# Reordering the seven block products of the layer-1 second MLP matmul, with their weight feed order and the final-chunk epilogue

A Trainium2 kernel in Tile, reviewed for correctness before it was run.

## The reference

~~~python
import jax, jax.numpy as jnp
from jax import lax
import numpy as np
D_MODEL = 1024
BATCH = 1
SEQ = 512
DEPTH = 2
GRID_W = 64
CTX_LEN = 256
FOUR_GROUPS = 4
FOUR_GC = D_MODEL // 8
FOUR_WIDTH = FOUR_GROUPS * FOUR_GC
NA_HEADS = 8
NA_HEAD_DIM = D_MODEL // 16
NA_WIDTH = NA_HEADS * NA_HEAD_DIM
NA_WIN_ROWS = 8
NA_WIN_COLS = 16
POOL_SIZES = (2, 4, 8, 16)
POOL_GC = D_MODEL // len(POOL_SIZES)
MLP_HIDDEN = 4 * D_MODEL
N_MOD = 6
RMS_EPS = 1e-6
N_EVEN = (DEPTH + 1) // 2
N_ODD = DEPTH // 2
kernel_name = "hybrid_fnet_natten_pool_dit_block"
def rms_norm(x, g):
    xf = x.astype(jnp.float32)
    y = xf * lax.rsqrt(jnp.mean(xf * xf, axis=-1, keepdims=True) + RMS_EPS)
    return (y * g.astype(jnp.float32)).astype(x.dtype)
def modulate(xn, shift, scale):
    return xn * (1.0 + scale) + shift
def sq_relu_mlp(u, w1, w2):
    a = jnp.maximum(u @ w1, 0.0)
    return (a * a) @ w2
def fourier_mix(f, w_four):
    B, N, _ = f.shape
    fg = f.reshape(B, N, FOUR_GROUPS, FOUR_GC).transpose(0, 2, 1, 3)
    mixed = jnp.fft.fft2(fg.astype(jnp.float32), norm="ortho").real.astype(f.dtype)
    out = jnp.einsum('bgnc,gcd->bngd', mixed, w_four)
    return out.reshape(B, N, FOUR_WIDTH)
def neighbourhood_attention(q, k, v, k_ctx, v_ctx, rpb):
    B, N, H, dh = q.shape
    rows = N // GRID_W
    wr = min(NA_WIN_ROWS, rows)
    def to_grid(a):
        return a.reshape(B, rows, GRID_W, H, dh).transpose(0, 3, 1, 2, 4)
    qg, kg, vg = to_grid(q), to_grid(k), to_grid(v)
    r = jnp.arange(rows)
    row_start = jnp.clip(r - wr // 2, 0, rows - wr)
    row_idx = row_start[:, None] + jnp.arange(wr)[None, :]
    kb = kg[:, :, row_idx]
    vb = vg[:, :, row_idx]
    cidx = jnp.arange(GRID_W)
    col_start = jnp.clip(cidx - NA_WIN_COLS // 2, 0, GRID_W - NA_WIN_COLS)
    col_mask = (cidx[None, :] >= col_start[:, None]) & (cidx[None, :] < col_start[:, None] + NA_WIN_COLS)
    dr = row_idx - r[:, None] + (NA_WIN_ROWS - 1)
    dc = jnp.clip(cidx[None, :] - cidx[:, None] + (NA_WIN_COLS - 1), 0, 2 * NA_WIN_COLS - 2)
    bias = rpb[:, dr[:, None, :, None], dc[None, :, None, :]]
    scale = dh ** -0.5
    s_win = jnp.einsum('bhrqd,bhrjkd->bhrqjk', qg, kb).astype(jnp.float32) * scale + bias.astype(jnp.float32)
    s_win = jnp.where(col_mask[:, None, :], s_win, -jnp.inf)
    s_win = s_win.reshape(B, H, rows, GRID_W, wr * GRID_W)
    s_ctx = jnp.einsum('bhrqd,blhd->bhrql', qg, k_ctx).astype(jnp.float32) * scale
    p = jax.nn.softmax(jnp.concatenate([s_win, s_ctx], axis=-1), axis=-1)
    p_win = p[..., :wr * GRID_W].reshape(B, H, rows, GRID_W, wr, GRID_W).astype(v.dtype)
    p_ctx = p[..., wr * GRID_W:].astype(v.dtype)
    o = jnp.einsum('bhrqjk,bhrjkd->bhrqd', p_win, vb) + jnp.einsum('bhrql,blhd->bhrqd', p_ctx, v_ctx)
    return o.transpose(0, 2, 3, 1, 4).reshape(B, N, H * dh)
def context_attention(qc, kc, vc):
    B, L, H, dh = qc.shape
    s = jnp.einsum('blhd,bmhd->bhlm', qc, kc).astype(jnp.float32) * (dh ** -0.5)
    p = jax.nn.softmax(s, axis=-1).astype(vc.dtype)
    return jnp.einsum('bhlm,bmhd->blhd', p, vc).reshape(B, L, H * dh)
def split_heads(a):
    return a.reshape(a.shape[0], a.shape[1], NA_HEADS, NA_HEAD_DIM)
def even_mixer(u, uc, w_in, w_four, q_g, k_g, rpb, w_out, update_ctx):
    p = u @ w_in
    f, q, k, v = jnp.split(p, [FOUR_WIDTH, FOUR_WIDTH + NA_WIDTH, FOUR_WIDTH + 2 * NA_WIDTH], axis=-1)
    q = rms_norm(split_heads(q), q_g)
    k = rms_norm(split_heads(k), k_g)
    v = split_heads(v)
    kvc = uc @ w_in[:, FOUR_WIDTH + NA_WIDTH:]
    kc, vc = jnp.split(kvc, [NA_WIDTH], axis=-1)
    kc = rms_norm(split_heads(kc), k_g)
    vc = split_heads(vc)
    o_four = fourier_mix(f, w_four)
    o_na = neighbourhood_attention(q, k, v, kc, vc, rpb)
    y = jnp.concatenate([o_four, o_na], axis=-1) @ w_out
    if not update_ctx:
        return y, None
    fc, qc = jnp.split(uc @ w_in[:, :FOUR_WIDTH + NA_WIDTH], [FOUR_WIDTH], axis=-1)
    qc = rms_norm(split_heads(qc), q_g)
    yc = jnp.concatenate([fourier_mix(fc, w_four), context_attention(qc, kc, vc)], axis=-1) @ w_out
    return y, yc
def multiscale_pool(u):
    N = u.shape[1]
    uf = u.astype(jnp.float32)
    zeros = jnp.zeros((uf.shape[0], 1, uf.shape[2]), jnp.float32)
    cs = jnp.concatenate([zeros, jnp.cumsum(uf, axis=1)], axis=1)
    t = jnp.arange(N)
    outs = []
    for gi, w in enumerate(POOL_SIZES):
        sl = slice(gi * POOL_GC, (gi + 1) * POOL_GC)
        lo = jnp.clip(t - w // 2, 0, N)
        hi = jnp.clip(t + w - w // 2, 0, N)
        csg = cs[..., sl]
        s = jnp.take(csg, hi, axis=1) - jnp.take(csg, lo, axis=1)
        cnt = (hi - lo).astype(jnp.float32)[None, :, None]
        outs.append(s / cnt - uf[..., sl])
    return jnp.concatenate(outs, axis=-1).astype(u.dtype)
def pool_mixer(u, w_pool, pool_scale):
    B, N, _ = u.shape
    pooled = multiscale_pool(u).reshape(B, N, len(POOL_SIZES), POOL_GC)
    y = jnp.einsum('bngc,gcd->bngd', pooled, w_pool).reshape(B, N, D_MODEL)
    return y * pool_scale
def setup_inputs(seed: int = 0) -> dict:
    key = jax.random.key(seed)
    ks = jax.random.split(key, 20)
    f32 = jnp.float32
    n = lambda k, s: jax.random.normal(k, s, f32)
    return {
        "x": n(ks[0], (BATCH, SEQ, D_MODEL)),
        "c": n(ks[1], (BATCH, D_MODEL)),
        "ctx": n(ks[2], (BATCH, CTX_LEN, D_MODEL)),
        "c_ctx": n(ks[3], (D_MODEL,)),
        "w_mod": n(ks[4], (DEPTH, D_MODEL, N_MOD * D_MODEL)) * D_MODEL ** -0.5,
        "b_mod": n(ks[5], (DEPTH, N_MOD * D_MODEL)) * 0.02,
        "norm1_g": 1.0 + 0.02 * n(ks[6], (DEPTH, D_MODEL)),
        "norm2_g": 1.0 + 0.02 * n(ks[7], (DEPTH, D_MODEL)),
        "w_in_even": n(ks[8], (N_EVEN, D_MODEL, FOUR_WIDTH + 3 * NA_WIDTH)) * D_MODEL ** -0.5,
        "w_four": n(ks[9], (N_EVEN, FOUR_GROUPS, FOUR_GC, FOUR_GC)) * FOUR_GC ** -0.5,
        "q_norm_g": 1.0 + 0.02 * n(ks[10], (N_EVEN, NA_HEAD_DIM)),
        "k_norm_g": 1.0 + 0.02 * n(ks[11], (N_EVEN, NA_HEAD_DIM)),
        "rpb": 0.1 * n(ks[12], (N_EVEN, NA_HEADS, 2 * NA_WIN_ROWS - 1, 2 * NA_WIN_COLS - 1)),
        "w_out_even": n(ks[13], (N_EVEN, FOUR_WIDTH + NA_WIDTH, D_MODEL)) * (FOUR_WIDTH + NA_WIDTH) ** -0.5,
        "w_pool": n(ks[14], (N_ODD, len(POOL_SIZES), POOL_GC, POOL_GC)) * POOL_GC ** -0.5,
        "pool_scale": 1.0 + 0.1 * n(ks[15], (N_ODD, D_MODEL)),
        "w_mlp1": n(ks[16], (DEPTH, D_MODEL, MLP_HIDDEN)) * D_MODEL ** -0.5,
        "w_mlp2": n(ks[17], (DEPTH, MLP_HIDDEN, D_MODEL)) * MLP_HIDDEN ** -0.5,
    }
def reference(x, c, ctx, c_ctx, w_mod, b_mod, norm1_g, norm2_g, w_in_even, w_four, q_norm_g, k_norm_g,
              rpb, w_out_even, w_pool, pool_scale, w_mlp1, w_mlp2):
    h, hc = x, ctx
    sc = jax.nn.silu(c)
    scc = jax.nn.silu(c_ctx)
    for l in range(DEPTH):
        update_ctx = any(j % 2 == 0 for j in range(l + 1, DEPTH))
        need_ctx_in = (l % 2 == 0) or update_ctx
        mod = (sc @ w_mod[l] + b_mod[l])[:, None, :]
        sh1, sc1, g1, sh2, sc2, g2 = jnp.split(mod, N_MOD, axis=-1)
        u = modulate(rms_norm(h, norm1_g[l]), sh1, sc1)
        if need_ctx_in:
            mod_c = scc @ w_mod[l] + b_mod[l]
            csh1, csc1, cg1, csh2, csc2, cg2 = jnp.split(mod_c, N_MOD, axis=-1)
            uc = modulate(rms_norm(hc, norm1_g[l]), csh1, csc1)
        if l % 2 == 0:
            e = l // 2
            y, yc = even_mixer(u, uc, w_in_even[e], w_four[e], q_norm_g[e], k_norm_g[e], rpb[e],
                               w_out_even[e], update_ctx)
        else:
            o = l // 2
            y = pool_mixer(u, w_pool[o], pool_scale[o])
            yc = pool_mixer(uc, w_pool[o], pool_scale[o]) if update_ctx else None
        h = h + g1 * y
        h = h + g2 * sq_relu_mlp(modulate(rms_norm(h, norm2_g[l]), sh2, sc2), w_mlp1[l], w_mlp2[l])
        if update_ctx:
            hc = hc + cg1 * yc
            hc = hc + cg2 * sq_relu_mlp(modulate(rms_norm(hc, norm2_g[l]), csh2, csc2), w_mlp1[l], w_mlp2[l])
    return h
_drawn_inputs = setup_inputs
def setup_inputs(seed=0):
    import zlib
    import numpy as np
    out = dict(_drawn_inputs(seed))
    spreads = {}
    factors = {'norm1_g': 6.137, 'norm2_g': 2.75, 'q_norm_g': 8.0, 'k_norm_g': 8.0, 'rpb': 8.0}
    for name, (base, spread) in spreads.items():
        noise = np.random.default_rng([zlib.crc32(name.encode()), seed]).standard_normal(out[name].shape)
        drawn = base * np.exp(spread * noise) if base else spread * noise
        out[name] = __import__('jax').numpy.asarray(drawn.astype(out[name].dtype))
    for name, factor in factors.items():
        out[name] = (out[name] * factor).astype(out[name].dtype)
    return out
~~~

## The kernel before

This version passed the check below.

Parts that the change does not touch are left out, as marked.

~~~python
from contextlib import ExitStack
import numpy as np
import concourse.bass as bass
import concourse.tile as tile
from concourse import mybir
from concourse._compat import with_exitstack
F32 = mybir.dt.float32
F32R = mybir.dt.float32r
AF = mybir.ActivationFunctionType
ALU = mybir.AluOpType
AX = mybir.AxisListType
PSUM = bass.MemoryType.PSUM
DRAM = bass.MemoryType.DRAM
P = 128
D = 1024
KT = D // P
N = 512
L = 256
H = 8
HALF = 256
EPS = 1e-6
NEG = -1.0e30
C_ID = 0
C_ONE = 128
C_MASK = 256
C_W = 400
BANDS = [(0, 0, 120), (112, 120, 232), (224, 232, 344), (336, 344, 456), (384, 456, 512)]
BAND_W = 288
@with_exitstack
def body(ctx: ExitStack, tc: tile.TileContext, x, c, cx, c_ctx, w_mod, b_mod, norm1_g, norm2_g,
# ... lines 31 to 33 left out
    cp = ctx.enter_context(tc.tile_pool(name="cp", bufs=1))
    tp = ctx.enter_context(tc.tile_pool(name="tp", bufs=4))
    pp = ctx.enter_context(tc.tile_pool(name="pp", bufs=1, space=PSUM))
    dp = ctx.enter_context(tc.tile_pool(name="dp", bufs=1, space=DRAM))
    PB = {"s": 3, "t": 2, "m": 3}
# ... lines 39 to 42 left out
    def small(s, w):
        return cp.tile([P, w], F32, tag=nm("c" + s), name=nm(s))
    def tmp(s, w, bufs=4):
        return tp.tile([P, w], F32, tag=f"{s}{w}", name=nm(s), bufs=bufs)
    def bank(tag, s):
        return pp.tile([P, 512], F32, tag=tag, name=nm(s), bufs=PB[tag])
    class Slots:
        def __init__(self, stack, name, sizes):
            self.p = stack.enter_context(tc.tile_pool(name=name, bufs=1))
            self.sizes = sizes
        def __call__(self, tag, s, dt=F32, shape=(P, 512)):
            return self.p.tile(list(shape), dt, tag=tag, name=nm(s), bufs=self.sizes[tag])
# ... lines 55 to 68 left out
    def split(src, hi, lo, eng=None):
        nc.scalar.copy(hi, src)
        (eng or nc.vector).tensor_tensor(lo, src, hi.bitcast(F32), op=ALU.subtract)
    def mm3(ps, lh, ll, rh, rl, start, stop):
        nc.tensor.matmul(ps, lh, rh, start=start, stop=False)
# ... lines 74 to 76 left out
    hp = ctx.enter_context(tc.tile_pool(name="hp", bufs=1))
    HT = hp.tile([P, KT, N], F32, name="h")
# ... lines 79 to 81 left out
    class Feed:
        def __init__(self, nr):
# ... lines 84 to 86 left out
            self.wait = {"w": [], "m": []}
            self.last, self.gap = 0.0, 2.5
            self.halves, self.ready = [], {}
            self.fin = None
# ... lines 91 to 106 left out
        def load(self, n=None):
            while self.loaded < len(self.items) and (n is None or n > 0):
# ... lines 109 to 136 left out
                if n is not None:
                    n -= 1
        def one(self, kind, auto=True, eng=None):
            if not self.wait[kind]:
                return False
            it = self.wait[kind][0]
            _, key, _, shape, raw, _ = it[0:6]
            if kind == "w":
# ... lines 145 to 156 left out
                def low():
                    (eng or nc.vector).tensor_tensor(lo, raw, hi.bitcast(F32), op=ALU.subtract)
                    if id(it) in self.chain:
                        after = self.chain.pop(id(it))
# ... lines 161 to 172 left out
            else:
# ... lines 174 to 176 left out
                if auto:
                    self.load()
            return True
        def lows(self):
            while self.due:
                self.due.pop(0)[1]()
        def beat(self):
            self.lows()
            for kind in ("w", "m"):
                if not (self.hold and kind == "w") and self.wait[kind] and pe[0] - self.wait[kind][0][5] > 4.0:
                    if kind == "w":
                        self.one("w", eng=self.eng)
                    elif self.wait["m"][0][1][2] == 0 and self.fin:
                        pass
                    elif pe[0] - self.last > (min(self.gap, 2.0) if self.wait["m"][0][1][0:2] == (0, 5) and self.gap < 100 else self.gap):
                        self.one("m")
                        self.last = pe[0]
        def get(self, key):
            while self.lag and key not in self.seen:
# ... lines 196 to 213 left out
        def mac(self, key, w):
            l, v, k = key
            if k == 0:
                if self.fin:
                    self.finish()
                self.acc = tp.tile([P, D], F32, tag="macc", name=nm("macc"), bufs=1)
# ... lines 220 to 225 left out
        def finish(self):
# ... lines 227 to 230 left out
            for g in range(4):
                nc.tensor.matmul(ps[32 * g:32 * g + 32, 0:256], ones[:, 0:32], self.acc[:, 256 * g:256 * g + 256],
                                 start=True, stop=True, tile_position=(0, 32 * g))
            ms = tp.tile([P, 256], F32, tag="ms", name=nm("ms"), bufs=2)
            nc.vector.tensor_copy(ms, ps[:, 0:256])
            later(lambda: self.columns(l, v, ms), 7.0 if l or v == 5 else 1.5)
        def row(self, l, v):
            pss = [bank("t", "pmv") for _ in range(2)]
            for ps, hf in zip(pss, range(2)):
                nc.tensor.matmul(ps, ones, self.acc[:, 512 * hf:512 * hf + 512], start=True, stop=True)
            r = tp.tile([P, D], F32, tag="macc", name=nm("mrow"), bufs=1)
            nc.sync.dma_start(r, b_mod[l:l + 1, D * v:D * (v + 1)].to_broadcast([P, D]))
# ... lines 243 to 261 left out
    W = Feed(5)
    W.pool(ctx, "wx", 5)
    O = Slots(ctx, "ox", {"o": 10})
    mix = ctx.enter_context(ExitStack())
    A = Slots(mix, "ax", {"a": 22})
    ph1 = mix.enter_context(ExitStack())
    B = Slots(ph1, "bx", {"b": 27, "ft": 1})
# ... lines 269 to 301 left out
    kc = cp.tile([P, C_W], F32, name="kc")
# ... lines 303 to 352 left out
    def nat_squares(tiles):
        n = len(tiles)
        ss = tp.tile([P, 2, n], F32, tag=f"ssn{n}", name=nm("ssn"), bufs=1)
# ... lines 356 to 388 left out
    md = [cp.tile([P, 2, 2, 2], F32, name=f"md{j}") for j in range(4)]
# ... lines 390 to 395 left out
    def mod_out(ps):
        ms = tp.tile([P, 256], F32, tag="ms", name=nm("ms"), bufs=2)
# ... lines 398 to 423 left out
    def make_u(k):
# ... lines 425 to 427 left out
        nc.vector.tensor_scalar(to_tiles(u), from_grid(nt[k]), sc, sh, op0=ALU.mult, op1=ALU.add)
        nc.vector.tensor_tensor(ul[k], u, uh[k].bitcast(F32), op=ALU.subtract)
    def u_mm(ps, piece, k, t):
        hi, lo = piece
# ... lines 432 to 531 left out
    def stacked(ps, r, t):
# ... lines 533 to 535 left out
        for a in range(2):
            s = O("o", "ks", F32R, (P, 4, 2, 64))
            src = heads(kn)[:, 4 * a:4 * a + 4, :]
            nc.scalar.copy(s[:, :, 0, :], src)
            nc.gpsimd.tensor_tensor(s[:, :, 1, :], src, s[:, :, 0, :].bitcast(F32), op=ALU.subtract)
            res.append(s)
        return res
# ... lines 543 to 586 left out
    def uc_b(k2):
        ucl[k2] = B("b", "ucl", F32R, (P, 2, L))
        nc.vector.tensor_tensor(ucl[k2], ucs[k2], uch[k2].bitcast(F32), op=ALU.subtract)
    V = [A("a", "V") for _ in range(4)]
    def context(i):
# ... lines 592 to 629 left out
    dtab = dp.tile([8, 16, 15, 48], F32, name="dtab")
# ... lines 631 to 662 left out
    def channel_tables():
        for dst, e in ((ag, 0), (bg, 1)):
            ps = bank("s", "pab")
            nc.tensor.matmul(ps, ftab[5][:, e * P:(e + 1) * P], w4, start=True, stop=True)
            if e:
                nc.vector.tensor_copy(dst, ps)
# ... lines 669 to 671 left out
    def fold(g, ps):
# ... lines 673 to 677 left out
        nc.vector.tensor_copy(fe[:, 0:257:256], f[:, 0:257:256])
        nc.vector.tensor_tensor(fo[:, 1:256], f[:, 1:256], f[:, 511:256:-1], op=ALU.subtract)
        later(lambda: channels(g, fe, fo), 3.5)
    def channels(g, fe, fo):
        pe_, po = bank("s", "pfe"), bank("s", "pfo")
        for s in range(3):
            nc.tensor.matmul(pe_[:, s * P:(s + 1) * P], fe[:, s * P:(s + 1) * P], ag[:, g * P:(g + 1) * P], start=True, stop=True)
        for s in range(2):
            nc.tensor.matmul(po[:, s * P:(s + 1) * P], fo[:, s * P:(s + 1) * P], bg[:, g * P:(g + 1) * P], start=True, stop=True)
        fa, fs = B("b", "fa"), B("b", "fs")
        nc.scalar.copy(fa[:, 0:384], pe_[:, 0:384])
        nc.scalar.copy(fs[:, 0:256], po[:, 0:256])
        later(lambda: positions(g, fa, fs), 2.0)
    def positions(g, fa, fs):
# ... lines 692 to 697 left out
        nc.scalar.copy(os_[:, 0:257], pO[:, 0:257])
        nc.vector.tensor_tensor(xo[:, 0:257], pE[:, 0:257], os_[:, 0:257], op=ALU.subtract)
        nc.vector.tensor_tensor(xo[:, 511:256:-1], pE[:, 1:256], os_[:, 1:256], op=ALU.add)
        xoh[g], xol[g] = O("o", "xoh", F32R), O("o", "xol", F32R)
# ... lines 702 to 752 left out
    WIN = [(0, 256), (0, 384), (128, 512), (256, 512)]
# ... lines 754 to 803 left out
    C = Slots(mix, "cx", {"q": 6, "qd": 1, "tb": 1, "t1": 2, "t2": 2, "pw": 6, "pc": 3, "pt": 6, "pu": 6, "ov": 1})
# ... lines 805 to 820 left out
    def q_low(h, ps):
        ql[h] = C("q", "ql", F32R)
        nc.vector.scalar_tensor_tensor(ql[h], ps, qk, qh[h].bitcast(F32), op0=ALU.mult, op1=ALU.subtract)
    def score_mm(ps, h, i, keys):
        qs = slice(i * P, (i + 1) * P)
        nc.tensor.matmul(ps, qh[h][:, qs], keys, start=True, stop=False)
        nc.tensor.matmul(ps, ql[h][:, qs], keys, start=False, stop=True)
        pe[0] += 2 * ps.shape[-1] / 2400.0
    def scores(h, a, what):
# ... lines 830 to 901 left out
    def sums(p):
        pr = bank("t", "prl")
        for i in range(4):
            for hd in range(2):
                nc.tensor.matmul(pr[64 * hd:64 * hd + 64, i * P:(i + 1) * P],
                                 st[2 * p + hd][2][:, i:i + 1].to_broadcast([P, 64]), ident, start=True, stop=True,
                                 tile_position=(0, 64 * hd))
        return pr
    def finish(p, pr):
# ... lines 911 to 918 left out
        def fourth():
            nc.vector.tensor_tensor(grid(aol[p]), o.rearrange("p (i r c) -> p r i c", i=4, r=8), grid(aoh[p]).bitcast(F32),
                                    op=ALU.subtract)
        nc.scalar.copy(o, pr)
        return [second, third, fourth]
# ... lines 924 to 941 left out
    plan = ["o . . ooo . o o",
# ... lines 943 to 949 left out
            "p pn n n . n ."]
    W.slow, W.eng = True, nc.gpsimd
    for s in range(H + 1):
        f = plan[s].split()
# ... lines 954 to 993 left out
        fill()
        if not first and len(side) > 2:
            while ahead:
                next_out()
    W.slow, W.eng = False, None
    nc.scalar.activation(warm, eps, AF.Sqrt)
    mix.close()
    M = Slots(ctx, "my", {"v": 12, "a": 6, "x": 3})
    W.pool(ctx, "wy", 3)
    tail = ctx.enter_context(ExitStack())
    Y = Slots(tail, "mz", {"v": 4, "y": 6, "z": 4, "bd": 1})
    W.gap = 1e9
    W.hold = True
    def slot_a(s, dt=F32R):
        turn_a.append(turn_a.pop(0))
        return (O("o", s, dt) if turn_a[-1] else M("a", s, dt))
    turn_a = [1, 0, 1, 1, 0, 1, 0, 1, 1, 0, 1, 0, 1, 1, 0, 1]
    turn_v = [0, 0, 0, 1]
    def slot_v(s, dt=F32R):
        turn_v.append(turn_v.pop(0))
        return (Y if turn_v[-1] else M)("v", s, dt)
    class Norm:
        def __init__(self, c0, l, v, hi, lo, own=(1, 3, 5, 6, 7), tags="y"):
            self.own, self.tags = own, tags
            self.c0, self.l, self.v, self.hi, self.lo = c0, l, v, hi, lo
            self.acc, self.sq, self.late = {}, None, []
            self.k = 0
        def add(self, d, eng=None):
            src = hT[d][:, self.c0:self.c0 + HALF]
            self.sum_up(eng)
            self.sq = Y("y", "sq", shape=(P, HALF))
            nc.scalar.activation(self.sq, src, AF.Square)
        def sum_up(self, eng=None):
            eng = eng or nc.vector
            if self.sq is not None:
                if eng in self.acc:
                    eng.tensor_tensor(self.acc[eng], self.acc[eng], self.sq, op=ALU.add)
                else:
                    self.acc[eng] = self.sq
                self.sq = None
        def sums(self):
            parts = [*self.acc.values(), self.sq]
            ps = bank("t", "pss")
            for j in range(2):
                for t in parts:
                    nc.tensor.matmul(ps[:, j:j + 1], t[:, j * P:(j + 1) * P], ones[:, 0:1], start=(t is parts[0]),
                                     stop=(t is parts[-1]))
            self.r = rstd_cols(ps[:, 0:2], 2, D)
        def spread(self):
            self.pr = rows(self.r, 2)
        def tile(self, n=1):
            for _ in range(n):
                k = self.k
                if k == KT:
                    break
                self.k += 1
                W.need(self.l, self.v)
                W.need(self.l, self.v - 1)
                scale, shift = mv[self.l, self.v], mv[self.l, self.v - 1]
                cs = slice(self.c0, self.c0 + HALF)
                t = Y(self.tags[k % len(self.tags)], "t", shape=(P, HALF))
                nc.vector.scalar_tensor_tensor(t, hT[k][:, cs], scale[:, k:k + 1], self.pr[:, 0:HALF],
                                               op0=ALU.mult, op1=ALU.mult)
                nc.scalar.activation(self.hi[k][:, cs], t, AF.Identity, bias=shift[:, k:k + 1])
                u = None
                if k not in self.own:
                    u = t
                    nc.gpsimd.tensor_tensor(u, t, self.hi[k][:, cs].bitcast(F32), op=ALU.subtract)
                self.late.append((k, t, u))
                self.low(k - 2)
            if self.k == KT:
                self.low(KT)
        def low(self, last):
            cs = slice(self.c0, self.c0 + HALF)
            while self.late and self.late[0][0] <= last:
                k, t, u = self.late.pop(0)
                shift = mv[self.l, self.v - 1][:, k:k + 1]
                if u is None:
                    nc.vector.scalar_tensor_tensor(self.lo[k][:, cs], t, shift, self.hi[k][:, cs].bitcast(F32),
                                                   op0=ALU.add, op1=ALU.subtract)
                else:
                    nc.scalar.activation(self.lo[k][:, cs], u, AF.Identity, bias=shift)
        def step(self, d):
            if d == 0:
                self.sums()
            elif d == 1:
                self.spread()
                self.tile()
            elif d > 1:
                self.tile(2)
    def half_pieces(hf):
        return (0, HALF) if hf == 0 else (HALF, N)
    def new_norm(l, v, hf, pair, **kw):
        return Norm(hf * HALF, l, v, *pair, **kw)
    def w1_items(l):
        w1v = w1[l].rearrange("(k p) n -> p k n", p=P)
        w2v = w2[l].rearrange("(c k p) n -> c p k n", p=P, k=KT)
        for c4 in range(4):
            for q in range(4):
                for e in range(2):
                    c0 = half_columns(c4, q) if l else c4 * 1024 + q * 256
                    yield ("w1", l, c4, q, e), w1v[:, 4 * e:4 * e + 4, c0:c0 + 256], 4, 256, None
            if l:
                yield from block_items(l, c4)
                continue
            for q in range(4):
                for e in range(2):
                    yield ("w2", l, c4, q, e), w2v[c4, :, 4 * e:4 * e + 4, q * 256:(q + 1) * 256], 4, 256, None
    def half_columns(c4, q):
        return 2048 * (q % 2) + 512 * c4 + 256 * (q // 2)
    PRODUCTS = ("11", "T3", "T1", "T2", "21", "22", "T4")
    def block_items(l, c4):
        def src(a, b, q):
            r0 = 2048 * a + 512 * c4 + 256 * q
            return w2[l, r0:r0 + 256, 512 * b:512 * b + 512].rearrange("(k p) n -> p k n", p=P)
        for name in PRODUCTS:
            for q in range(2):
                key = ("w2", l, c4, name, q)
                if name in ("11", "21", "22"):
                    yield key, src(int(name[0]) - 1, int(name[1]) - 1, q), 2, 512, None
                else:
                    parts, role = {"T1": (((0, 0), (0, 1)), (("a", q), True)), "T2": (((1, 1),), (("a", q), True)),
                                   "T4": (((1, 0),), (("a", q), False)),
                                   "T3": (((0, 1), (1, 1)), (("c", q), False))}[name]
                    yield key, [src(a, b, q) for a, b in parts], 2, 512, role
    mods = m0 + m1
    for l in range(2):
        for i, (key, src, a, b, role) in enumerate(w1_items(l)):
            W.w(key, src, a, b, role)
            if l or i >= 2:
                some(mods, 2 if l == 0 and i in (2, 3, 5, 8) else 1)
        if l == 0:
            wpv = w_pool[0].rearrange("g (k p) n -> p (g k) n", p=P)
            for g2 in range(2):
                W.w(("wp", g2), wpv[:, 4 * g2:4 * g2 + 4, :], 4, 256)
    W.load()
    bd = Y("bd", "bd", shape=(P, 4 * BAND_W))
    nc.sync.dma_start(bd, kband)
    pair = ([slot_v("vh") for _ in range(KT)], [slot_v("vl") for _ in range(KT)])
    nA, nB = new_norm(0, 4, 0, pair, tags="yz"), new_norm(0, 4, 1, pair, tags="yz")
    for hf, own, other in ((0, nA, None), (1, nB, nA)):
        c0, c1 = half_pieces(hf)
        for d in range(KT):
            if hf == 0 and d < len(early):
                ps = early[d]
                out_mm(ps, 1, d, (3,), (aoh, aol), c0, c1)
            else:
                ps = bank("m", "pwo")
                out_mm(ps, 1, d, range(4), (aoh, aol), c0, c1)
            if hf and d % 4 == 3:
                for q in range(2):
                    W.done(("o", 1, d // 4, q))
            add_h(d, ps, mv[0, 2], c0, c1)
            own.add(d, hf and d % 3 == 2 and nc.gpsimd)
            if other:
                other.step(d - 1)
            if hf == 0:
                if d in (1, 3, 5):
                    W.one("w", eng=nc.gpsimd)
                elif d in (2, 6):
                    W.one("m")
                tick()
            elif d == 7:
                W.one("w", eng=nc.gpsimd)
    def act(ps, slot):
        a, a2 = M("x", "a"), M("x", "a2")
        th, tl = slot("ah"), slot("al")
        nc.scalar.activation(a, ps, AF.Relu)
        nc.scalar.activation(th, a, AF.Square)
        nc.vector.tensor_tensor(a2, a, a, op=ALU.mult)
        nc.vector.tensor_tensor(tl, a2, th.bitcast(F32), op=ALU.subtract)
        return th, tl
    def mlp(l, v, slot, nB, tile_done, half_done, between=None):
        vh, vl = v
        waiting = []
        def w1_mm(ps, c4, q, m, c0, c1, ks=range(KT)):
            for k in ks:
                hi, lo = W.get(("w1", l, c4, q, k // 4))
                mm3(ps[:, c0:c1], hi[:, k % 4, m * P:(m + 1) * P], lo[:, k % 4, m * P:(m + 1) * P],
                    vh[k][:, c0:c1], vl[k][:, c0:c1], k == 0, k == KT - 1)
                if k % 2 and k < 6 and c1 == N:
                    tick()
        def w2_mm(ps, c4, q, m, ah, c0, c1):
            for k in range(KT):
                hi, lo = W.get(("w2", l, c4, q, k // 4))
                mm3(ps[:, 0:c1 - c0], hi[:, k % 4, m * P:(m + 1) * P], lo[:, k % 4, m * P:(m + 1) * P],
                    ah[k][0][:, c0:c1], ah[k][1][:, c0:c1], k == 0, k == KT - 1)
                if k % 2 and k < 6:
                    tick()
        def free(name, c4, q):
            for e in range(2):
                W.done((name, l, c4, q, e))
        for c4 in range(4):
            ah = []
            first = 0
            if c4 == 0:
                pss = [bank(tg, "pw1") for tg in ("m", "m", "m", "s")]
                for hf in range(2):
                    c0, c1 = half_pieces(hf)
                    if hf == 0:
                        for ks in (range(6), range(6, KT)):
                            for i in range(2):
                                w1_mm(pss[i], c4, 0, i, c0, c1, ks)
                                if between:
                                    between.pop(0)()
                            if ks[0] == 0 and l == 0:
                                nB.sums()
                        if l:
                            nB.sums()
                        w1_mm(pss[2], c4, 1, 0, c0, c1, range(2 * l))
                        nB.spread()
                        nB.tile(2)
                        w1_mm(pss[2], c4, 1, 0, c0, c1, range(2 * l, KT))
                        nB.tile(3)
                        w1_mm(pss[3], c4, 1, 1, c0, c1)
                        nB.tile(3)
                        continue
                    for i in range(4):
                        w1_mm(pss[i], c4, i // 2, i % 2, c0, c1)
                        ah.append(act(pss[i], slot))
                        if i % 2:
# ... lines 1215 to 1291 left out
    def band(zs, bs, d, tag="m"):
# ... lines 1293 to 1295 left out
        for b in bs:
            o0, o1 = BANDS[b][1:]
            at = 288 * g + {0: 0, 4: 232}.get(b, 120)
            nc.tensor.matmul(ps[:, o0 - first:o1 - first], zs[b][:, d * P:(d + 1) * P], bd[:, at:at + o1 - o0],
                             start=True, stop=True)
            pe[0] += 0.22
        return lambda: add_h(d, ps, gate, first, BANDS[bs[-1]][2])
# ... lines 1303 to 1309 left out
    uB.tile(2)
    late[0]()
    uB.tile(KT)
# ... lines 1313 to 1330 left out
    nA.tile(2)
    late[0]()
    for g2 in range(2):
        W.done(("wp", g2))
    last = [band(zs, (3, 4), d, "sst"[d]) for d in range(3)]
    nA.tile(KT)
    added = []
    def add_b(n):
        for _ in range(n):
            d = len(added)
            added.append(d)
            last[d]()
            nB.add(d, d % 3 == 2 and nc.gpsimd)
    def rest(n):
        last.extend([band(zs, (3, 4), len(last) + i, "s") for i in range(n)])
        add_b(n)
    add_b(3)
    W.hold = False
    W.one("w", eng=nc.gpsimd)
    def mlp_blocks(l, v, nB, between):
        vh, vl = v
        A11, S3, A12, A22, S1, S2, S4 = range(7)
        left = {"11": A11, "T3": S3, "21": A12, "T1": S1, "T2": S2, "T4": A22, "22": S4}
        def w1_mm(ps, c4, q, m, c0, c1, ks=range(KT)):
            for k in ks:
# ... lines 1356 to 1369 left out
        def sums(q):
            jj = q // 2
            if q % 2 == 0:
                parts("11", jj)
                tt(S3, A11, S3, ALU.subtract, jj)
                parts("T3", jj)
            else:
                tt(S2, A22, S3, ALU.add, jj)
                tt(S1, S2, A11, ALU.subtract, jj)
                parts("T1", jj)
                tt(S4, S2, A12, ALU.subtract, jj)
        def parts(name, jj):
            hi, lo = M("v", "sh", F32R), M("v", "sl", F32R)
            split(two(left[name], jj), hi, lo)
            sp.setdefault(name, {})[jj] = (hi, lo)
        def product(name, pss, cont, i_first=True, last=None):
            order = ([(i, j) for i in range(2) for j in range(4)] if i_first else
                     [(i, j) for jj in range(2) for i in range(2) for j in (2 * jj, 2 * jj + 1)])
            for i, j in order:
# ... lines 1389 to 1394 left out
                nc.tensor.matmul(ps, lh, rh, start=not go, stop=False, skip_group_check=cont)
                nc.tensor.matmul(ps, lh, rl, start=False, stop=False, skip_group_check=cont)
                nc.tensor.matmul(ps, ll, rh, start=False, stop=j == 3, skip_group_check=cont)
                pe[0] += 3 * 512 / 2400.0
                if j % 2:
                    tick()
                if last and j == 3:
                    last(i)
            sp.pop(name)
            for q in range(2):
                W.done(("w2", l, c4, name, q))
        def free(name, c4, q):
            for e in range(2):
                W.done((name, l, c4, q, e))
        def into(acc, i, ps, op=ALU.add, fresh=False):
            if fresh:
                nc.scalar.copy(acc[:, i, :], ps)
            elif op == ALU.subtract:
                nc.vector.tensor_tensor(acc[:, i, :], acc[:, i, :], ps, op=op)
            else:
                nc.vector.tensor_tensor(acc[:, i, :], ps, acc[:, i, :], op=op)
        def store(acc, i, t, b):
            nc.sync.dma_start(out[0, t * P:(t + 1) * P, 512 * b:512 * b + 512], acc[:, i, :])
        def stream(t, b):
            return HT[:, 4 * b:4 * b + 4, t * P:(t + 1) * P]
        def turn(k):
            ps = bank("t", "pht")
            for t in range(4):
                nc.tensor.transpose(ps[:, t * P:(t + 1) * P], hT[k][:, t * P:(t + 1) * P], ident)
            nc.scalar.copy(hT[k], ps)
        def base(a, i, t, b, op):
            acc, g = ac[a][:, i, :], mv[l, 5][:, 512 * b:512 * b + 512]
            if a:
                nc.vector.tensor_tensor(acc, ac[1][:, i, :], acc, op=ALU.add)
            nc.vector.tensor_tensor(acc, acc, g, op=ALU.mult)
            wide = acc.rearrange("p (k n) -> p k n", k=4)
            nc.vector.tensor_tensor(wide, stream(t, b), wide, op=op)
        for c4 in range(4):
            sp = {}
            final = c4 == 3
            if c4 == 0:
                pss = [bank(tg, "pw1") for tg in ("m", "m", "m", "s")]
                for hf in range(2):
                    c0, c1 = half_pieces(hf)
                    if hf == 0:
                        for ks in (range(6), range(6, KT)):
                            for i in range(2):
                                w1_mm(pss[i], c4, 0, i, c0, c1, ks)
                                if between:
                                    between.pop(0)()
                        nB.sums()
                        w1_mm(pss[2], c4, 1, 0, c0, c1, range(2))
                        nB.spread()
                        nB.tile(2)
                        w1_mm(pss[2], c4, 1, 0, c0, c1, range(2, KT))
                        nB.tile(3)
                        w1_mm(pss[3], c4, 1, 1, c0, c1)
                        nB.tile(3)
                        tail.close()
                        W.behind = True
                        G = Slots(ctx, "mg", {"e": 1, "acc": 5})
                        E = G("e", "E", shape=(P, 7, 4, 256))
                        ac = [G("acc", "acc", shape=(P, 2, 512)) for _ in range(5)]
                        continue
                    for i in range(4):
                        w1_mm(pss[i], c4, i // 2, i % 2, c0, c1)
                        act(pss[i], i // 2, i % 2)
                        if i % 2:
                            free("w1", c4, i // 2)
                            sums(i // 2)
                        tick()
                        W.gap, W.hold = 3.8, False
                        for k in (2 * i, 2 * i + 1):
                            turn(k)
            done = 2 if c4 == 0 else 0
            for q in range(4):
                if q >= done:
                    for m in range(2):
                        ps = bank("m", "pw1")
                        w1_mm(ps, c4, q, m, 0, N)
                        act(ps, q, m)
                        if m:
                            free("w1", c4, q)
                        tick()
                    sums(q)
                if final and q == 0:
                    W.need(l, 5)
                    for a, t, b, op in ((0, 0, 0, ALU.add), (3, 2, 1, ALU.subtract), (2, 2, 0, ALU.add), (4, 0, 1, ALU.subtract)):
                        for i in range(2):
                            later(lambda a=a, i=i, t=t, b=b, op=op: base(a, i, t + i, b, op))
            flush()
            def banks(tags):
                return [bank(t, "pw2") for t in tags]
            g0, g1 = (mv[l, 5][:, 0:512], mv[l, 5][:, 512:D]) if final else (None, None)
            xs = {}
            def more(name):
                for jj in range(2):
                    parts(name, jj)
            def gated(a, i, src, g, op):
                y = M("x", "y")
                nc.vector.tensor_tensor(y, src, g, op=ALU.mult)
                nc.vector.tensor_tensor(ac[a][:, i, :], ac[a][:, i, :], y, op=op)
            A = banks("mm")
            product("11", A, False, last=lambda i: into(ac[1], i, A[i], fresh=c4 in (0, 3)))
            parts("T2", 0)
            C = banks("ss")
            product("T3", C, False, last=None if final else lambda i: into(ac[3], i, C[i], fresh=c4 == 0))
            parts("T2", 1)
            Dk = banks("ms")
            product("T1", Dk, False, last=None if final else lambda i: into(ac[3], i, Dk[i]))
            more("21")
            B = banks("tt")
            product("T2", B, False, last=lambda i: into(ac[1], i, B[i], ALU.subtract))
            more("22")
            if final:
                for i in range(2):
                    xs[i] = M("x", "xc")
                    nc.vector.tensor_tensor(xs[i], Dk[i], ac[1][:, i, :], op=ALU.add)
                for i in range(2):
                    nc.vector.tensor_tensor(xs[i], C[i], xs[i], op=ALU.add)
            def sum_a(i):
                if final:
                    gated(0, i, A[i], g0, ALU.add)
                    store(ac[0], i, i, 0)
                else:
                    into(ac[0], i, A[i], fresh=c4 == 0)
            product("21", A, True, last=sum_a)
            more("T4")
            if final:
                for i in range(2):
                    gated(3, i, xs[i], g1, ALU.subtract)
                    store(ac[3], i, 2 + i, 1)
            def sum_e(i):
                if final:
                    y = M("x", "y")
                    nc.vector.tensor_tensor(y, Dk[i], ac[1][:, i, :], op=ALU.add)
                    gated(4, i, y, g1, ALU.subtract)
                    store(ac[4], i, i, 1)
                else:
                    into(ac[4], i, Dk[i], fresh=c4 == 0)
            if final:
                for i in range(2):
                    gated(2, i, ac[1][:, i, :], g0, ALU.add)
            product("22", Dk, True, last=sum_e)
            def sum_f(i):
                if final:
                    gated(2, i, C[i], g0, ALU.add)
                    store(ac[2], i, 2 + i, 0)
                else:
                    into(ac[2], i, C[i], fresh=c4 == 0)
            product("T4", C, True, last=sum_f)
    mlp_blocks(1, pair, nB, [lambda n=n: rest(n) for n in (3, 2, 0, 0)])
def _constants():
    kc = np.zeros((P, C_W), np.float64)
    kc[:, C_ID:C_ID + P] = np.eye(P)
    kc[:, C_ONE:C_ONE + P] = 1.0
    cl = np.arange(P) % 16
    for var, i in enumerate((0, 1, 3)):
        q = 16 * i + cl
        start = np.clip(q - 8, 0, 48)
        key = 16 * (i - 1) + np.arange(48)
        ok = (key[None, :] >= start[:, None]) & (key[None, :] < start[:, None] + 16)
        kc[:, C_MASK + 48 * var:C_MASK + 48 * var + 48] = np.where(ok, 0.0, NEG)
    kf = np.zeros((6, P, 257), np.float64)
    k = np.arange(257)
    for s in range(2):
        n = np.arange(P) + P * s
        ang = 2 * np.pi * ((n[:, None] * k[None, :]) % N) / N
        kf[s] = np.cos(ang) / 256
        kf[3 + s] = np.sin(ang) / 256
    kf[2, 0] = np.where(k % 2, -1.0, 1.0) / 256
    m = np.arange(P)
    ang = 2 * np.pi * ((m[:, None] * m[None, :]) % P) / P
    kf[5, :, 0:P] = np.cos(ang)
    kf[5, :, P:2 * P] = np.sin(ang)
    t = np.arange(N)
    kb = np.zeros((P, 4, BAND_W), np.float64)
    for g, w in enumerate((2, 4, 8, 16)):
        lo, hi = np.clip(t - w // 2, 0, N), np.clip(t + w - w // 2, 0, N)
        i = t[:, None]
        full = ((i >= lo) & (i < hi)) / (hi - lo) - (i == t)
        for (t0, o0, o1), at in ((BANDS[0], 0), (BANDS[1], 120), (BANDS[4], 232)):
            kb[:, g, at:at + o1 - o0] = full[t0:t0 + P, o0:o1]
    return {"kconst": kc.astype(np.float32), "kfour": kf.astype(np.float32),
            "kband": kb.reshape(P, 4 * BAND_W).astype(np.float32)}
_INS = ["x", "c", "ctx", "c_ctx", "w_mod", "b_mod", "norm1_g", "norm2_g", "w_in_even", "w_four", "q_norm_g",
        "k_norm_g", "rpb", "w_out_even", "w_pool", "pool_scale", "w_mlp1", "w_mlp2"]
def kernel(**inputs):
    import concourse.bacc as bacc
    from concourse.bass_utils import run_bass_kernel_spmd
    nc = bacc.Bacc("TRN2", target_bir_lowering=False, num_devices=1, dynamic_dma_scratch_size=2048)
    arrays = {f"in_{n}": np.ascontiguousarray(inputs[n]) for n in _INS}
    arrays.update(_constants())
    args = [nc.dram_tensor(n, a.shape, mybir.dt.from_np(a.dtype), kind="ExternalInput").ap()
            for n, a in arrays.items()]
    args.append(nc.dram_tensor("out", (1, N, D), F32, kind="ExternalOutput").ap())
    with tile.TileContext(nc) as tc:
        body(tc, *args)
    r = run_bass_kernel_spmd(nc, [arrays], core_ids=[0])
    return r.results[0]["out"]
~~~

## The change

The layer-1 MLP's second matmul is computed per hidden chunk as seven Winograd-style block products, accumulated over PSUM banks A, B, C and Dk. The change runs them as 11, T3, T1, T2, 22, T4, 21 instead of ending 21, 22, T4, and reorders the weight feed list and the operand splits to match. The T2-to-T4 weight chain becomes shorter, and the kernel ends on the product with the simplest epilogue. In the last chunk, `C[i]` and `ac[1]` are now added first and gated once, where two gated additions were used before.

~~~diff
--- before.py
+++ after.py
@@ -1100,9 +1100,9 @@
                 for e in range(2):
                     yield ("w2", l, c4, q, e), w2v[c4, :, 4 * e:4 * e + 4, q * 256:(q + 1) * 256], 4, 256, None
     def half_columns(c4, q):
         return 2048 * (q % 2) + 512 * c4 + 256 * (q // 2)
-    PRODUCTS = ("11", "T3", "T1", "T2", "21", "22", "T4")
+    PRODUCTS = ("11", "T3", "T1", "T2", "22", "T4", "21")
     def block_items(l, c4):
         def src(a, b, q):
             r0 = 2048 * a + 512 * c4 + 256 * q
             return w2[l, r0:r0 + 256, 512 * b:512 * b + 512].rearrange("(k p) n -> p k n", p=P)
@@ -1501,49 +1501,48 @@
             product("T3", C, False, last=None if final else lambda i: into(ac[3], i, C[i], fresh=c4 == 0))
             parts("T2", 1)
             Dk = banks("ms")
             product("T1", Dk, False, last=None if final else lambda i: into(ac[3], i, Dk[i]))
-            more("21")
+            more("22")
             B = banks("tt")
             product("T2", B, False, last=lambda i: into(ac[1], i, B[i], ALU.subtract))
-            more("22")
+            more("T4")
             if final:
                 for i in range(2):
                     xs[i] = M("x", "xc")
                     nc.vector.tensor_tensor(xs[i], Dk[i], ac[1][:, i, :], op=ALU.add)
                 for i in range(2):
                     nc.vector.tensor_tensor(xs[i], C[i], xs[i], op=ALU.add)
-            def sum_a(i):
-                if final:
-                    gated(0, i, A[i], g0, ALU.add)
-                    store(ac[0], i, i, 0)
-                else:
-                    into(ac[0], i, A[i], fresh=c4 == 0)
-            product("21", A, True, last=sum_a)
-            more("T4")
-            if final:
-                for i in range(2):
-                    gated(3, i, xs[i], g1, ALU.subtract)
-                    store(ac[3], i, 2 + i, 1)
             def sum_e(i):
                 if final:
                     y = M("x", "y")
                     nc.vector.tensor_tensor(y, Dk[i], ac[1][:, i, :], op=ALU.add)
                     gated(4, i, y, g1, ALU.subtract)
                     store(ac[4], i, i, 1)
                 else:
                     into(ac[4], i, Dk[i], fresh=c4 == 0)
+            product("22", Dk, True, last=sum_e)
+            more("21")
             if final:
                 for i in range(2):
-                    gated(2, i, ac[1][:, i, :], g0, ALU.add)
-            product("22", Dk, True, last=sum_e)
+                    gated(3, i, xs[i], g1, ALU.subtract)
+                    store(ac[3], i, 2 + i, 1)
             def sum_f(i):
                 if final:
-                    gated(2, i, C[i], g0, ALU.add)
+                    y = M("x", "y")
+                    nc.vector.tensor_tensor(y, C[i], ac[1][:, i, :], op=ALU.add)
+                    gated(2, i, y, g0, ALU.add)
                     store(ac[2], i, 2 + i, 0)
                 else:
                     into(ac[2], i, C[i], fresh=c4 == 0)
             product("T4", C, True, last=sum_f)
+            def sum_a(i):
+                if final:
+                    gated(0, i, A[i], g0, ALU.add)
+                    store(ac[0], i, i, 0)
+                else:
+                    into(ac[0], i, A[i], fresh=c4 == 0)
+            product("21", A, True, last=sum_a)
     mlp_blocks(1, pair, nB, [lambda n=n: rest(n) for n in (3, 2, 0, 0)])
 def _constants():
     kc = np.zeros((P, C_W), np.float64)
     kc[:, C_ID:C_ID + P] = np.eye(P)
~~~

## The check

The check is the build for the chip, then a run in the instruction-level simulator with its race detector on. The run must end, and the outputs must be finite and agree with the reference within bounds. The ways it can end:

A. it passes
B. a data race: two accesses to the same memory (SBUF, PSUM or DRAM) that nothing orders, a PSUM bank conflict among them
C. a semaphore race: a wait that different increments can meet, or an increment or clear that is not ordered with a wait and can change what the wait sees
D. deadlock or hang: instructions wait on each other for ever, whether the build finds the cycle, the simulator stops, or the run times out
E. NaN or inf turns up in an output or on the way
F. wrong values: finite, but they differ from the reference by more than the check allows
G. a read of memory that was never written or still holds another tile's data, or an access out of bounds
H. the build refuses the kernel: no space, an operand or instruction that the hardware rules do not allow, or a check of the builder such as low-precision accumulation
I. the chip stops the program with an error

## The review, before the run

**Feed order.** `PRODUCTS` and the `product(...)` calls both run 11, T3, T1, T2, 22, T4, 21, so `W.get` asks for weights in load order. The chain kept under `("a", q)` still goes T1, T2, T4. Only the two "22" items now lie between T2 and T4, so raw buffers are held for less time. The feed internals are not shown, but nothing visible gets tighter.

**Split operands, `M("v")`, 12 slots.** Each product holds four tiles.
- 11, T3 and T1 fill the 12, and T2's parts wait for slots of 11, as before.
- From then on the pairs T2+22, 22+T4 and T4+21 hold eight each. Safe.
- `more("22")`, `more("T4")` and `more("21")` read S4, A22 and A12 in `E`. All are complete after `sums` and are not rewritten until the next chunk's `act`. Safe.

**PSUM.**
- A takes two "m" banks, C two "s", Dk one of each and B two "t". That is exactly 3, 3 and 2.
- A now stays open from "11" to "21". `into(ac[1], i, A[i])` reads it midway and "21" continues with `start=False`.
- Each group owns a whole bank. By the Trainium skill's page "PSUM — Partial Sum Buffer", a `first_mm` matmul clears written bits only in its own bank, so the longer opening is harmless.
- The next chunk's first `bank("m", "pw1")` can take Dk[0]'s slot, and the others follow `sum_a`. No cycle.

**Numerics and stores.**
- `(C + ac[1]) * g0` equals the two old gated additions up to rounding.
- `ac[1]` is complete after T2.
- The four stored accumulators cover disjoint quarters of `out`. Safe.

**Scratch, `M("x")`, 3 slots.** This place deserves the least trust. The pool is `M = Slots(ctx, "my", {"v": 12, "a": 6, "x": 3})`. In the final chunk, first writes under tag "x" now come in this order:
1. `xs[0] = M("x", "xc")` takes slot 1.
2. `xs[1]` takes slot 2. The last readers of both are the multiplies in `gated(3, i, xs[i], g1, ALU.subtract)`, and these now stand after `product("22", ...)`.
3. `sum_e(0)`, called inside `product("22", Dk, True, last=sum_e)`, runs `y = M("x", "y")` and writes `Dk[0] + ac[1]`. This takes slot 3.
4. `gated(4, 0, y, g1, ...)` allocates its own `y = M("x", "y")` and must write `src * g` into it while reading the first `y`. This needs a fourth slot.

None of the three slots can come free.
- The first `y` is released only after the multiply of step 4, which is the instruction that is waiting.
- `xs[0]` is released only after the multiply in `gated(3, 0, ...)`. That multiply also first-writes an "x" tile, and its turn in the tag comes after step 4.
- Reordering other work does not help. Even if that multiply could go earlier, it would itself find no free "x" slot once step 3 has been placed.

The old order fitted exactly. While `xs` was live, only `sum_a` and `gated(3)` ran, each with one `y`, so 2 + 1 = 3. `sum_e`, with its two `y` tiles, came after `xs` was dead. The new `sum_f` also needs two, but it follows `gated(3)` and would fit.

Chunks 0 to 2 never enter these `final` branches, so the fault sits only in the unrolled last chunk. Slots are allocated when the schedule is built, so the wait should show there as a slot deadlock, before any simulation. Moving `gated(3)` ahead of product 22, or giving "x" a fourth slot, would break the cycle.

**Races and uninitialised reads.** Tile orders all accesses here, and every accumulator is still written fresh or by `base` before use.

Chances: A 4%, B 0.5%, C 0.5%, D 92%, E 0.5%, F 1%, G 0.5%, H 1%, I 0%.

Forecast: D.

## The result

The version deadlocked.

~~~text
DeadlockException: Deadlock detected!
Tile y_1924_9151 (needed by I-9152, InstTensorTensor from kernel.py::1495) is waiting for a slot of tag 'x' of pool 'my' (bufs=3); all of that tag's slots are held by xc_1921_9131, xc_1922_9133, y_1923_9149.
If the tiles on a line above must be live at the same time, raise bufs= for their tag or give some of them another tag.
  line 1590, in kernel: with tile.TileContext(nc) as tc:
~~~

## The repair

A later version passed the same check. Against the failing version:

~~~diff
--- before.py
+++ after.py
@@ -1484,20 +1484,20 @@
                             later(lambda a=a, i=i, t=t, b=b, op=op: base(a, i, t + i, b, op))
             flush()
             def banks(tags):
                 return [bank(t, "pw2") for t in tags]
             g0, g1 = (mv[l, 5][:, 0:512], mv[l, 5][:, 512:D]) if final else (None, None)
             xs = {}
             def more(name):
                 for jj in range(2):
                     parts(name, jj)
-            def gated(a, i, src, g, op):
-                y = M("x", "y")
+            def gated(a, i, src, g, op, y=None):
+                y = M("x", "y") if y is None else y
                 nc.vector.tensor_tensor(y, src, g, op=ALU.mult)
                 nc.vector.tensor_tensor(ac[a][:, i, :], ac[a][:, i, :], y, op=op)
             A = banks("mm")
             product("11", A, False, last=lambda i: into(ac[1], i, A[i], fresh=c4 in (0, 3)))
             parts("T2", 0)
             C = banks("ss")
             product("T3", C, False, last=None if final else lambda i: into(ac[3], i, C[i], fresh=c4 == 0))
             parts("T2", 1)
             Dk = banks("ms")
@@ -1510,33 +1510,33 @@
                 for i in range(2):
                     xs[i] = M("x", "xc")
                     nc.vector.tensor_tensor(xs[i], Dk[i], ac[1][:, i, :], op=ALU.add)
                 for i in range(2):
                     nc.vector.tensor_tensor(xs[i], C[i], xs[i], op=ALU.add)
             def sum_e(i):
                 if final:
                     y = M("x", "y")
                     nc.vector.tensor_tensor(y, Dk[i], ac[1][:, i, :], op=ALU.add)
-                    gated(4, i, y, g1, ALU.subtract)
+                    gated(4, i, y, g1, ALU.subtract, y)
                     store(ac[4], i, i, 1)
                 else:
                     into(ac[4], i, Dk[i], fresh=c4 == 0)
             product("22", Dk, True, last=sum_e)
             more("21")
             if final:
                 for i in range(2):
-                    gated(3, i, xs[i], g1, ALU.subtract)
+                    gated(3, i, xs[i], g1, ALU.subtract, xs[i])
                     store(ac[3], i, 2 + i, 1)
             def sum_f(i):
                 if final:
                     y = M("x", "y")
                     nc.vector.tensor_tensor(y, C[i], ac[1][:, i, :], op=ALU.add)
-                    gated(2, i, y, g0, ALU.add)
+                    gated(2, i, y, g0, ALU.add, y)
                     store(ac[2], i, 2 + i, 0)
                 else:
                     into(ac[2], i, C[i], fresh=c4 == 0)
             product("T4", C, True, last=sum_f)
             def sum_a(i):
                 if final:
                     gated(0, i, A[i], g0, ALU.add)
                     store(ac[0], i, i, 0)
                 else:
~~~

## Which parts matter

Each of these was run through the same check:

- only the part of the repair at lines 1493 to 1494 (from `def gated(a, i, src, g, op):`) of the failing version: deadlocked, as before
- the repair without its part at lines 1519 to 1519 (from `gated(4, i, y, g1, ALU.subtract)`) of the failing version: deadlocked, as before
- the repair without its part at lines 1527 to 1527 (from `gated(3, i, xs[i], g1, ALU.subtract)`) of the failing version: passed the check
- the repair without its part at lines 1533 to 1533 (from `gated(2, i, y, g0, ALU.add)`) of the failing version: passed the check

## Why

**The lines.** Tag "x" has three slots: `M = Slots(ctx, "my", {"v": 12, "a": 6, "x": 3})`. Only the last chunk (`final = c4 == 3`) takes the branches at fault. There the change moved `product("22", Dk, True, last=sum_e)` ahead of the `gated(3, i, xs[i], g1, ALU.subtract)` loop. So `sum_e` now runs while both `xs` tiles are still needed.

**The order of first writes to tag "x", in code order:**
1. `xs[0] = M("x", "xc")`: xc_1921.
2. `xs[1]`: xc_1922.
3. `y` in `sum_e(0)`, written with `Dk[0]` plus `ac[1]`: y_1923.
4. `y = M("x", "y")` inside `gated(4, 0, y, g1, ...)`: y_1924. Its first write is `nc.vector.tensor_tensor(y, src, g, op=ALU.mult)`, line 1495 in the message.
5. Later, after product 22, come the two `gated(3, ...)` calls. They hold the last reads of `xs`, and each takes an "x" tile of its own.

The three holders are those of steps 1 to 3, and the waiter is step 4. The slot of y_1923 cannot come free, because the waiting multiply is the instruction that reads it as `src`. The slots of xc_1921 and xc_1922 come free only after the multiplies of step 5. Those also need a slot of this tag, and their turn comes after step 4. In this order four tiles must be live at once, and there are three slots.

In the version before, the only code that took "x" tiles while `xs` was live was `sum_a` and the `gated(3)` loop. Each needed one `y` at a time, a peak of 3. `sum_e`, with its two `y` tiles, came after the last read of `xs`.

**What the repair does.** `gated` gains `y=None` and can write its product into a tile the caller already holds. With `gated(4, i, y, g1, ALU.subtract, y)`, `sum_e` needs one "x" tile instead of two. The peak is then `xs[0]`, `xs[1]` and `y`: exactly 3.

The runs of parts decide which lines count:
- The new parameter alone still deadlocked, since no call passes a tile.
- Without the edit to the `gated(4)` call the kernel still deadlocked.
- Without the edit to the `gated(3)` call it passed. That call needs `xs[0]`, `xs[1]` and one `y`, which is 3.
- Without the edit to the `gated(2)` call it passed. `sum_f` needs two tiles and comes after `xs` is dead.

So the parameter and the `gated(4)` edit together are what is needed. The other two call edits spare slots but are not needed, each with the other in place. Leaving out both at once was not run; by the count it should pass.

This is a cure: the need for a fourth live tile is gone, and the products and sums are unchanged.

**Not settled.** Moving the `gated(3)` loop ahead of product 22 would also bring the peak to 3 by the count (not run). A fourth "x" slot would satisfy the count too, but whether SBUF has room for it is not shown (not run).

## On a chip

Nothing would reach a chip: the exception is raised at `with tile.TileContext(nc) as tc`, before `run_bass_kernel_spmd` is called. It is still a true shortage rather than an over-strict check, since in the order in which the code first writes them four tiles have to be live in three slots. This rests on the code and the tool message.

## The review in hindsight

The review was right, and its numbered list of first writes under tag "x" decided it. It placed both `xs` tiles and the `y` of `sum_e(0)` in the three slots. It then found that `gated(4, 0, y, g1, ...)` needs a fourth while reading the third. The message names the same three holders and the same waiter.

Two further steps held up. The review saw that the later `gated(3)` multiply could not rescue the schedule, because it needs an "x" slot itself. It also said that `sum_f` "would fit" with its two tiles, and the run without the `gated(2)` edit passed.

The two fixes it proposed, moving `gated(3)` or adding a fourth slot, differ from the repair made, and neither was run.

## What to carry to other kernels

When blocks of work are reordered, recount the peak of live tiles for every slot tag over the new order, helpers included: a helper that takes a scratch tile while its argument comes from the same tag costs two slots. A tag that was exactly full at its peak in the old order has no room there for one more live tile. Writing an elementwise result into the tile it reads removes the extra slot, as the run here showed; check first that the old value has no later reader and that input and output name exactly the same elements. Confirm which call sits at the peak, because here the edits to the other two calls without that one left the deadlock.
